# A change to a kernel

A Trainium2 kernel in raw Bass. Each change is traced through the code before it is run; then its result is given, and at the end why.

## The inputs

From the reference program:

~~~python
D_MODEL = 1024
BATCH = 1
SEQ = 512
DEPTH = 1
HEAD_DIM = 64
DSA_HEADS = 8
DIFF_HEADS = 4
DIFF_DIM = 64
IDX_HEADS = 8
IDX_DIM = 64
TOPK_MAX = 256
D_FF = 4 * D_MODEL
ROPE_THETA = 10000.0
EPS = 1e-6
Q_BLOCK = 128
NEG = -1e30
DSA_W = DSA_HEADS * HEAD_DIM
DIFF_W = DIFF_HEADS * 2 * DIFF_DIM
MIX_W = DSA_W + DIFF_W
IN_SIZES = (DSA_W, DSA_W, DSA_W,
            IDX_HEADS * IDX_DIM, IDX_DIM, IDX_HEADS,
            DIFF_W, DIFF_W, DIFF_W)
IN_COLS = int(sum(IN_SIZES))
SPLIT_POINTS = tuple(int(v) for v in np.cumsum(IN_SIZES)[:-1])
f32 = jnp.float32
N_HEADS_ATTN = 8
N_KV_HEADS = 2
HEAD_DIM_ATTN = 64
ATTN_GROUP = N_HEADS_ATTN // N_KV_HEADS
WINDOW = 128
ATTN_BLOCK = WINDOW
N_REL_BUCKETS = 32
REL_MAX_DISTANCE = 128
N_HEADS_MLSTM = 4
HEAD_DIM_MLSTM = 128
MLSTM_CHUNK = 64
CONV_WIDTH = 5
ATTN_Q_W = N_HEADS_ATTN * HEAD_DIM_ATTN
ATTN_KV_W = N_KV_HEADS * HEAD_DIM_ATTN
MLSTM_W = N_HEADS_MLSTM * HEAD_DIM_MLSTM
MLSTM_GATE_W = 2 * 2 * N_HEADS_MLSTM
def setup_inputs(seed=0):
    out = dict(first_inputs(seed))
    for name, value in second_inputs(seed + 1).items():
        if name != "x":
            out[name + "_2"] = value
    return out
def setup_inputs(seed=0):
    import zlib
    import numpy as np
    out = dict(_drawn_inputs(seed))
    spreads = {}
    factors = {'g_post_mix': 2.721,
     'g_pre_mlp': 2.857,
     'g_post_mlp': 2.903,
     'lambda_q1': 8.0,
     'norm1_g_2': 8.0,
     'attn_q_gain_2': 8.0,
     'attn_k_gain_2': 8.0,
     'attn_sink_2': 8.0,
     'rel_bias_table_2': 2.926,
     'mlstm_conv_b_2': 64.0,
     'mlstm_out_gain_2': 8.0,
     'merge_b_2': 8.0,
     'norm2_g_2': 4.714,
     'b_router_group_2': 5.27,
     'b_router_expert_2': 7.163}
    for name, (base, spread) in spreads.items():
        noise = np.random.default_rng([zlib.crc32(name.encode()), seed]).standard_normal(out[name].shape)
        drawn = base * np.exp(spread * noise) if base else spread * noise
        out[name] = __import__('jax').numpy.asarray(drawn.astype(out[name].dtype))
    for name, factor in factors.items():
        out[name] = (out[name] * factor).astype(out[name].dtype)
    return out
~~~

## The kernel

This version passes the check below. Parts that the changes do not touch are left out, as marked.

~~~python
import math
from contextlib import ExitStack
import numpy as np
import concourse.bass as bass
from concourse import mybir
F32 = mybir.dt.float32
I32 = mybir.dt.int32
ALU = mybir.AluOpType
ACT = mybir.ActivationFunctionType
AX = mybir.AxisListType
P = 128
D = 1024
SEQ = 512
NT = SEQ // P
KT = D // P
# ... lines 16 to 25 left out
CONV = 5
DM = 128
MROWS = 36
NE, NG, EPG = 32, 4, 8
BLK = 64
NBLK = -(-SEQ // BLK)
N_SMALL = 15
MAXJOBS = 2 * SEQ // BLK
ROUND = 1.5 * 2.0 ** 23
FIXED = 3
DOUBLE_AT = (6, 12, 18, 24)
DOUBLES = len(DOUBLE_AT)
STATIC = NE + DOUBLES
BLOCKS = STATIC + MAXJOBS + 2
# ... lines 40 to 52 left out
def build(nc, io, out):
    ctx = ExitStack()
    with ctx:
        def sb(name, shape, dt=F32):
            return ctx.enter_context(nc.sbuf_tensor(name, shape, dt))
        def sem(name):
            return ctx.enter_context(nc.semaphore(name))
        ps = ctx.enter_context(nc.psum_tensor("ps", [P, 8, 512], F32))
        W = sb("W", [P, 8 * 4096 + 8 * 516])
# ... lines 62 to 65 left out
        hT = W[:, 7 * 4096:8 * 4096].rearrange("p (k t) -> p k t", k=KT)
        mix = sb("mix", [P, NT, D])
        yT = sb("yT", [P, KT, SEQ])
        cbuf = W[:, 8 * 4096:]
        stage = sb("stage", [P, 2, D])
        smb = sb("smb", [P, 4, 512])
        ptb = sb("ptb", [P, 2, 512])
        gb = sb("gb", [P, D])
        ident = sb("ident", [P, P])
        cmask = sb("cmask", [P, 512])
# ... lines 76 to 82 stand in the diff
            a = cur[0]
            cur[0] += n
            assert cur[0] <= 640
            return small[:, a:a + n]
        ss, std, rstd = col(16), col(16), col(16)
# ... lines 88 to 151 left out
        WO_FINAL = (19, 20, 21, 22)
# ... lines 153 to 169 left out
        wmask = smb[0:8, 2, :]
        bline = smb[0:8, 3, :]
        colsb = gw[3].rearrange("p (q i r) -> p q i r", q=3, i=NT)
# ... lines 173 to 180 stand in the diff
        convb = sb("convb", [P, 8])
        gateb = sb("gateb", [P, 16])
        sink = sb("sink", [P, 8])
        gqk = sb("gqk", [P, 2])
        mergeb = sb("mergeb", [P, 16])
# ... lines 186 to 193 stand in the diff
        lg = cbuf[:, 0:NT * (NG + NE)].rearrange("p (i c) -> p i c", i=NT)
        msel = cbuf[:, 256:256 + 3 * NT * NE].rearrange("p (q i e) -> p q i e", q=3, i=NT)
        both_rows = cbuf[:, 256 + 2 * NT * NE:256 + 3 * NT * NE]
        sums = cbuf[:, 640:640 + 4 * NE].rearrange("p (q e) -> p q e", q=4)
        third_and_pair = cbuf[:, 576:896].rearrange("p (q z) -> p q z", q=2)[:, :, 0:NE]
        r_pick = cbuf[:, 768:1024].rearrange("p (c i e) -> p c i e", c=2, i=NT)
        wpos = sb("wpos", [P, 2, NT])
        tokid = sb("tokid", [P, 2, NT])
        iot = sb("iot", [P, P])
        idcol = sb("idcol", [BLK, 4], I32)
        tables = cmask[0:1, 0:MAXJOBS + NE].bitcast(I32)
        jobs, placed = tables[:, 0:MAXJOBS], tables[:, MAXJOBS:]
        njobs = sb("njobs", [1, 1], I32)
# ... lines 207 to 209 left out
        def work(*shape):
            n = int(np.prod(shape))
            a = rcur[0]
            rcur[0] += n
            assert rcur[0] <= 1024
            v = rtw[:, a:a + n]
            names = "abc"[:len(shape)]
            if len(shape) == 1:
                return v
            return v.rearrange(f"p ({' '.join(names)}) -> p {' '.join(names)}", **dict(zip(names, shape)))
# ... lines 220 to 223 left out
        r_sel = work(NT, EPG, NG)
        r_rank = work(NT, NE)
# ... lines 226 to 241 stand in the diff
        hidT = yTw[:, 1536:1792].rearrange("p (k t) -> p k t", k=4)
        slot_weight = yTw[64:128, 3200:3200 + BLOCKS]
        sgate, hid = yTw[64:128, 1920:2432], yTw[64:128, 2688:3200]
        row_ids = small[0:BLK, cur[0]:cur[0] + BLOCKS].bitcast(I32)
        id_work = small[0:BLK, cur[0] + BLOCKS:cur[0] + 2 * BLOCKS]
# ... lines 247 to 280 left out
        dv = sem("dv")
        ac = sem("ac")
        sumsq_done, std_done = sem("sumsq_done"), sem("std_done")
        turn_src, turn_done, turn_evac = sem("turn_src"), sem("turn_done"), sem("turn_evac")
# ... lines 285 to 293 left out
        y_done, x_ready = sem("y_done"), sem("x_ready")
# ... lines 295 to 312 left out
        gate_prod, gate_kept, gate_read = sem("gate_prod"), sem("gate_kept"), sem("gate_read")
# ... lines 314 to 320 stand in the diff
        wu_load = [sem(f"wu_load{s}") for s in range(3)]
# ... lines 322 to 325 left out
        EXPERT = ("xt", "xT", "gu", "silu", "hid", "ht", "hT", "down", "ys")
        ex = {n: sem(f"ex_{n}") for n in EXPERT}
# ... lines 328 to 338 left out
        for chunk, dst in ((4, qaT), (5, kaT)):
# ... lines 340 to 351 left out
        C_GATES = b + 1
# ... lines 353 to 398 left out
        M1 = units[N_UNITS1]["m"]
# ... lines 400 to 410 left out
        for half in range(2):
# ... lines 412 to 447 left out
        T_PRE, T_MIX, T_MLP, T_N1, T_BR, T_N2 = range(6)
        NORM = {T_PRE: 0, T_MLP: 1, T_N1: 2, T_N2: 3}
        def turn_bank(n, i, half):
            if n in (T_MIX, T_MLP):
                return 2 + half
            if n == T_PRE:
                return (2 * i + half) % 7
            if n == T_BR:
                return i
            return (2 * i + half) % 4
        TURNS1 = [(T_MIX, 0), (T_MIX, 1), (T_MIX, 2), (T_MLP, 0), (T_MIX, 3), (T_MLP, 1), (T_MLP, 2), (T_MLP, 3)]
        def turned_by(n, i):
            if n in (T_MIX, T_MLP):
                return 8 + sum(len(turned_halves(a)) for a, _ in TURNS1[:TURNS1.index((n, i)) + 1])
            return {T_PRE: 0, T_N1: 20, T_BR: 28, T_N2: 32}[n] + len(turned_halves(n)) * (i + 1)
# ... lines 463 to 472 left out
        def _(sp):
            for i in range(NT):
                sp.dma_start(x[:, i, :], io["x"][0, i * P:(i + 1) * P, :]).then_inc(x_load[i], 16)
            def load(c, src):
# ... lines 477 to 479 left out
                dst = kv_view(c) if c == C_GATES else ring_view(c, k, n)
# ... lines 481 to 550 left out
            sp.wait_ge(turn_evac, turned_by(T_BR, NT - 1))
# ... lines 552 to 558 left out
            sp.dma_start(views[1][1 - first], source[1 - first][1]).then_inc(loads[1 - first][1], 16)
# ... lines 560 to 569 stand in the diff
            sp.dma_start(views[2][1], source[1][2]).then_inc(wu_load[2], 16)
            sp.wait_ge(idT_done, 2)
            sp.dma_start(views[2][2], source[2][2]).then_inc(wd_load[2], 16)
            sp.wait_ge(job_ready, 1)
            for q in range(FIXED, NE):
                at = next(b for r, b in ORDER if r == q) - FIXED
                which = sp.value_load(placed[0:1, at:at + 1], min_val=0, max_val=NE - 1)
                sp.wait_ge(ex["gu"], last_of(q - 3) + 1)
                for j in range(2):
                    sp.dma_start(views[q % 3][j], source[j][which]).then_inc(loads[j][q % 3], 16)
                sp.wait_ge(ex["down"], last_of(q - 3) + 1)
# ... lines 581 to 599 left out
        def _(pool):
            step = [0]
            def then(ins):
                step[0] += 1
                ins.then_inc(zero_ready, 1)
                pool.wait_ge(zero_ready, step[0])
# ... lines 606 to 637 left out
            def gate_w_sums(c):
# ... lines 639 to 650 left out
                pool.tensor_tensor(s1_, a11, a21, ALU.subtract).then_inc(w_sums, 1)
# ... lines 652 to 664 left out
            pool.wait_ge(hsum_done, 8)
# ... lines 666 to 672 stand in the diff
            pool.wait_ge(u_done, 1)
# ... lines 674 to 676 left out
            then(pool.memset(allone, 1.0))
# ... lines 678 to 683 stand in the diff
            out_sum("M1", wo_b(0, 0), wo_b(1, 1), ALU.add)
            out_sum("M6", wo_b(0, 0), wo_b(0, 1), ALU.add)
            pool.wait_ge(ids_ready, 1)
            for s in range(2):
                pool.wait_ge(h_store[s], 16 * (NT // 2))
            def gather_tokens(s):
                pool.sem_inc(fetches, 1)
                pool.indirect_dma_start(out=xs[0:BLK, s, :], out_offset=None, in_=h_dram,
                                        in_offset=bass.IndirectOffsetOnAxis(ap=idcol[:, s:s + 1], axis=0),
                                        bounds_check=SEQ - 1, oob_is_err=False).then_inc(gather[s], 16)
            nth = [0]
            def index_column(col_, b):
                nth[0] += 1
                pool.tensor_copy(idcol[:, col_:col_ + 1], row_ids[:, b:b + 1]).then_inc(idcol_ready, 1)
# ... lines 698 to 730 left out
            with pool.If(n > 0):
                with pool.Fori(0, n) as j:
                    pool.wait_ge(ex["xt"], j + (STATIC + 2))
                    pool.tensor_copy(idcol[:, 0:1], row_ids[:, bass.ds(j + (STATIC + 2), 1)]).then_inc(idcol_ready, 1)
                    pool.wait_ge(idcol_ready, j * 2 + (base + 1))
                    gather_tokens(0)
                    pool.wait_ge(ex["ys"], j + (STATIC + 1))
                    pool.tensor_copy(idcol[:, 2:3], row_ids[:, bass.ds(j + STATIC, 1)]).then_inc(idcol_ready, 1)
# ... lines 739 to 742 left out
        def _(pe):
            free_when = {}
            def take(*banks):
                for b in banks:
                    if b in free_when:
                        pe.wait_ge(*free_when.pop(b))
            pe.wait_ge(const_ready, 2)
# ... lines 750 to 757 stand in the diff
                    else:
                        pe.wait_ge(mnorm_done, i + 1)
                    for half in turned_halves(n):
                        b = turn_bank(n, i, half)
                        take(b)
                        for k in range(4):
                            f = (4 * half + k) * P
                            t = src[:, i, f:f + P] if src is not None else stage[:, i % 2, f:f + P]
# ... lines 766 to 772 stand in the diff
                    pe.wait_ge(ring_load[c % 2], 16 * (c // 2 + 1))
                    chunk_seen[0] = c
            def group(bank, wait, value):
                take(bank)
                free_when[bank] = (wait, value)
            pe.wait_ge(x_load[1], 32)
            pe.transpose(ps[:, 7, 0:KT], vec_rows[0:KT], ident[0:KT, 0:KT]).then_inc(vecs_done, 1)
# ... lines 780 to 782 left out
            pe.transpose(ps[:, 7, P:P + N_VECS], vec_rows, ident[0:N_VECS, 0:N_VECS]).then_inc(vecs_done, 1)
            free_when[7] = (vecs_taken, 2)
            turn(T_PRE, [2, 3])
            pe.wait_ge(turn_evac, 8)
# ... lines 787 to 892 left out
            for a in range(N_STEPS + 3):
# ... lines 894 to 901 left out
                if piece(a):
                    g, part = piece(a)
# ... lines 904 to 1263 left out
            for name in WO[:6]:
                wo_product(name)
# ... lines 1266 to 1293 stand in the diff
            pe.wait_ge(masks_ready, 1)
            pe.wait_ge(sel_ready, 1)
# ... lines 1296 to 1316 stand in the diff
                ins.then_inc(ex["xt"], 1)
            wviews = [[expert_w[s][j].rearrange("p (k n) -> p k n", k=k) for j, k in enumerate((8, 8, 4))] for s in range(3)]
            def gate_up(s, w, ks=range(KT)):
# ... lines 1320 to 1323 left out
                if KT - 1 in ks:
                    ins.then_inc(ex["gu"], 1)
                return ins
            def turn_hidden():
# ... lines 1328 to 1330 left out
                ins.then_inc(ex["ht"], 1)
            def down(s):
# ... lines 1333 to 1336 left out
                ins.then_inc(ex["down"], 1)
            def turn_rows(n):
                pe.wait_ge(ex["hid"], n + 1)
                turn_hidden()
            def block_down(n):
                q, _ = ORDER[n]
                pe.wait_ge(ex["hT"], n + 1)
                pe.wait_ge(wd_load[q % 3], 16 * (q // 3 + 1))
                if n:
                    pe.wait_ge(ex["ys"], n)
# ... lines 1347 to 1353 stand in the diff
                pe.wait_ge(wg_load[q % 3], 16 * (q // 3 + 1))
                pe.wait_ge(wu_load[q % 3], 16 * (q // 3 + 1))
                if n == LAST_IN_0:
                    gate_up(s, q % 3, range(4)).then_inc(ov["half_free"], 1)
# ... lines 1358 to 1363 stand in the diff
                    block_down(n - 1)
                turn_rows(n)
            block_down(STATIC - 1)
            pe.wait_ge(job_ready, 1)
            n = pe.value_load(njobs[0:1, 0:1], min_val=0, max_val=MAXJOBS)
            with pe.If(n > 0):
                with pe.Fori(0, n) as j:
                    pe.wait_ge(ex["xT"], j + (STATIC + 1))
# ... lines 1372 to 1383 left out
        def _(act):
            steps = [0]
            def then(ins):
                steps[0] += 1
                ins.then_inc(ac, 1)
                act.wait_ge(ac, steps[0])
# ... lines 1390 to 1392 left out
            def norm(n, i):
                q = 4 * NORM[n] + i
                if n == T_PRE:
                    act.wait_ge(x_load[i], 32 if i == 1 else 16)
                else:
                    act.wait_ge(x_ready, WO_FINAL[i] if n == T_N2 else {T_MLP: 0, T_N1: 4}[n] + i + 1)
                sumsq(scratch if n == T_MLP else ptb[:, :, :], x[:, i, :].rearrange("p (a b) -> p a b", a=2), ss[:, q:q + 1], sumsq_done, q + 1)
                act.activation(std[:, q:q + 1], ss[:, q:q + 1], ACT.Sqrt, bias=epsc[:, 0:1], scale=1.0 / D
                               ).then_inc(std_done, 1)
# ... lines 1402 to 1417 left out
            for name, pattern in VECS[1:]:
                src = io[name][0].rearrange(pattern, p=P)
# ... lines 1420 to 1434 left out
            def dense1(g):
                kind, _, _, dst = G1[g]
# ... lines 1437 to 1539 left out
            def dense(n):
# ... lines 1541 to 1544 left out
                src = ps[:, bank, :]
# ... lines 1546 to 1676 left out
            for c in (2, 3):
# ... lines 1678 to 1680 left out
                gate_sigmoids(c, False)
# ... lines 1682 to 1688 stand in the diff
            def take_half(i, half):
                act.wait_ge(turn_done, turned_by(T_N2, i) - 1 + half)
                act.activation(hT[:, 4 * half:4 * half + 4, i * P:(i + 1) * P],
                               ps[:, turn_bank(T_N2, i, half), :].rearrange("p (k t) -> p k t", k=4), ACT.Copy
# ... lines 1693 to 1726 stand in the diff
            def rows(n, s):
                act.wait_ge(ex["down"], n)
                act.activation(ys[0:64, s, 0:512], ps[0:64, 4, :], ACT.Copy)
                act.activation(ys[0:64, s, 512:1024], ps[64:128, 4, :], ACT.Copy).then_inc(ex["ys"], 1)
# ... lines 1731 to 1736 stand in the diff
                    rows(n, (n - 1) % 2)
            act.wait_ge(job_ready, 1)
# ... lines 1739 to 1745 left out
        def _(dve):
            steps = [0]
            def then(ins):
                steps[0] += 1
                ins.then_inc(dv, 1)
                dve.wait_ge(dv, steps[0])
            def bc(col_, n):
                return col_.unsqueeze(len(col_.shape)).broadcast_to(list(col_.shape) + [n])
            turned = [0]
            def take_turned(n, i, halves=None, taken=1):
                for half in halves or turned_halves(n):
                    g = turned[0]
                    turned[0] += 1
                    dve.wait_ge(turn_done, g + 1)
                    src = ps[:, turn_bank(n, i, half), :].rearrange("p (k t) -> p k t", k=4)
                    dst = (yT if n == T_BR else hT)[:, 4 * half:4 * half + 4, i * P:(i + 1) * P]
                    if n == T_BR:
                        then(dve.tensor_tensor(dst, src, bc(gcol[:, 4, 4:8], P), ALU.mult))
                        dve.tensor_tensor(dst, dst, sigT[:, :, i * P:(i + 1) * P], ALU.mult).then_inc(turn_evac, 1)
                    else:
                        gi = {T_PRE: 0, T_MIX: 1, T_MLP: 2, T_N1: 3}[n]
                        dve.tensor_tensor(dst, src, bc(gcol[:, gi, 4 * half:4 * half + 4], P), ALU.mult
                                          ).then_inc(turn_evac, taken)
            def norm_stage(n, i):
                q = 4 * NORM[n] + i
# ... lines 1771 to 1779 stand in the diff
                                             in1=gb[:, :].rearrange("p (q k) -> p q k", k=KT),
# ... lines 1781 to 1784 left out
            def norm(n):
                for a in range(NT + 1):
                    if a < NT:
                        norm_stage(n, a)
                    if a >= 1:
                        take_turned(n, a - 1)
            def add_normed(e, n, i):
# ... lines 1792 to 1801 left out
                dve.tensor_tensor(x[:, i, :], x[:, i, :], st, ALU.add).then_inc(x_ready, 1)
            dve.wait_ge(const_ready, 2)
            dve.wait_ge(vecs_done, 1)
            dve.tensor_copy(gcol[:, 0, :], ps[:, 7, 0:8]).then_inc(vecs_taken, 1)
# ... lines 1806 to 1813 left out
            for i in (2, 3):
                take_turned(T_PRE, i, range(1), 2)
# ... lines 1816 to 1822 stand in the diff
            dve.wait_ge(vecs_taken, 2)
# ... lines 1824 to 1828 left out
            dve.sem_inc(lam_dot, 1)
# ... lines 1830 to 1843 left out
            def dense1(g):
                kind, _, _, dst = G1[g]
# ... lines 1846 to 2046 left out
            s1, acc, both, spare = (smb[:, n, :] for n in range(4))
# ... lines 2048 to 2263 left out
            def head_sum(r):
# ... lines 2265 to 2273 left out
                for b_ in range(2):
                    dst = mix[:, 2 * b_:2 * b_ + 2, at]
# ... lines 2276 to 2363 left out
            def wo_post(name, t):
                n = WO.index(name)
                dve.wait_ge(y_done, 16 + 2 * n + t + 1)
                if n:
                    dve.wait_ge(x_ready, 8 + 2 * (n - 1) + t + 1)
                for pair, half, op in goes_to[name]:
                    at = x[:, 2 * pair + t, half * 512:(half + 1) * 512]
                    ins = dve.tensor_tensor(at, at, ps[:, wo_bank[name] + t, :], op)
                ins.then_inc(x_ready, 1)
            for name in WO[:5]:
                for t in range(2):
# ... lines 2375 to 2386 stand in the diff
            dve.tensor_scalar(block_start, iot[:, 0:BLOCKS], float(BLK), None, ALU.mult)
            then(dve.tensor_scalar(r_place, iot[:, 0:8], -64.0, None, ALU.add))
# ... lines 2389 to 2395 stand in the diff
                then(dve.tensor_reduce(out_max, vals, AX.X, ALU.max))
                then(dve.tensor_tensor(eq, vals, bc(out_max, n), ALU.is_equal))
# ... lines 2398 to 2402 left out
            dve.tensor_tensor(r_gd, gl, bc(r_gm, NG), ALU.subtract).then_inc(r_exp, 1)
# ... lines 2404 to 2408 left out
            dve.wait_ge(route_act, 5)
            dve.tensor_tensor(r_dv, r_v2, r_v1, ALU.subtract).then_inc(r_exp, 1)
# ... lines 2411 to 2415 left out
            both = msel[:, 2, :, :]
            dve.tensor_tensor(both, msel[:, 0, :, :], msel[:, 1, :, :], ALU.add).then_inc(sel_ready, 1)
# ... lines 2418 to 2421 left out
            dve.wait_ge(route_act, 6)
# ... lines 2423 to 2426 left out
            then(dve.tensor_tensor(wpos[:, 0, :], r_low, r_gm, ALU.mult))
# ... lines 2428 to 2433 stand in the diff
            then(dve.tensor_reduce(r_ov, more, AX.X, ALU.add))
            rest = slice(FIXED, NE)
            then(dve.tensor_scalar(r_one, r_ov[:, rest], 1.0, None, ALU.is_equal))
            then(dve.tensor_tensor_scan(r_ord, allone[:, rest], r_one, 0.0, ALU.mult, ALU.add))
# ... lines 2438 to 2454 stand in the diff
                                          in1=ranks, op0=ALU.mult, op1=ALU.add))
            then(dve.scalar_tensor_tensor(out=over, in0=ranks, scalar=float(BLK),
# ... lines 2457 to 2464 left out
            for c in range(2):
                four = slice(NT * c, NT * (c + 1))
# ... lines 2467 to 2504 stand in the diff
                    ins = dve.tensor_copy(xsT[:, s, 4 * half:4 * half + 4, :],
                                          ps[:, half, 0:4 * 96].rearrange("p (k t) -> p k t", k=4)[:, :, 0:BLK])
                ins.then_inc(ex["xT"], 1)
# ... lines 2508 to 2524 stand in the diff
                with dve.Fori(0, n) as j:
# ... lines 2526 to 2548 left out
def kernel(**inputs):
# ... lines 2550 to 2552 left out
    arrays, io = {}, {}
    given = {name: np.ascontiguousarray(inputs[name]) for name in _INS}
    for name, a in {**given, **shape_constants()}.items():
        arrays[f"in_{name}"] = a
        io[name] = nc.dram_tensor(f"in_{name}", a.shape, mybir.dt.from_np(a.dtype), kind="ExternalInput").ap()
# ... lines 2558 to 2561 left out
~~~

## The check

Each version is built for the chip and then run in the instruction-level simulator with its race detector on. The run must end, and the outputs must be finite and agree with the reference within bounds. A version can fail by a data race, a semaphore race, a deadlock, NaN or inf, wrong values, a read of memory that it has not written, or a refusal by the build. The simulator fills memory that was never written with NaN and refuses most reads of bytes that still belong to an earlier tile.

## Change 1, to the kernel above

~~~diff
--- before.py
+++ after.py
@@ -76,7 +76,7 @@
         fmask = sb("fmask", [P, P])
         rope = yT[:, 0:2, :]
         ones = sb("ones", [P, P])
-        gcol = sb("gcol", [P, 6, 8])
+        gcol = sb("gcol", [P, 7, 8])
         small = sb("small", [P, 640])
         cur = [0]
         def col(n):
@@ -173,8 +173,8 @@
         COL_ROWS = (0, 1, 3)
         VECS = (("g_pre_mix", "(k p) -> k p"), ("g_pre_mlp", "(k p) -> k p"), ("norm1_g_2", "(k p) -> k p"),
                 ("mlstm_out_gain_2", "h p -> h p"), ("g_diff_sub", "(k p) -> k p"), ("mlstm_conv_b_2", "(k p) -> k p"),
-                ("merge_b_2", "(k p) -> k p"), ("mlstm_conv_w_2", "w (k p) -> (w k) p"))
-        N_VECS = 3 * KT + 4 + 1 + 8 + 16 + 8 * CONV
+                ("merge_b_2", "(k p) -> k p"), ("mlstm_conv_w_2", "w (k p) -> (w k) p"), ("norm2_g_2", "(k p) -> k p"))
+        N_VECS = 3 * KT + 4 + 1 + 8 + 16 + 8 * CONV + KT
         vec_rows = mix[0:N_VECS, 1, 0:P]
         mden = sb("mden", [P, 4, 4])
         convw = sb("convw", [P, 8, CONV])
@@ -186,8 +186,9 @@
         btab = sb("btab", [NE, 8])
         yTw = yT[:, :, :].rearrange("p a b -> p (a b)")
         late = 3456
-        wr = smb[:, 0, 0:KT * (NG + NE)].rearrange("p (k e) -> p k e", k=KT)
-        lgT = smb[0:NG + NE, 1, :]
+        wr = smb[:, 0, :].rearrange("p (k e) -> p k e", k=KT)
+        halves_sum = yTw[0:64 + NG + NE, late + 2 * P:late + 2 * P + NG + NE]
+        lgT = smb[0:64 + NG + NE, 1, :]
         ltri = yTw[:, late:late + P]
         allone = yTw[:, late + P:late + 2 * P]
         br = sb("br", [P, NG + NE])
@@ -226,16 +227,14 @@
         r_ov, r_cum, block_start = work(NE), work(NE), work(BLOCKS)
         r_two, r_jobs, r_near, r_far = (work(NE) for _ in range(4))
         r_one, r_ord, r_neg, r_move = (work(NE - FIXED) for _ in range(4))
+        r_first, r_at, r_col = work(2 * NT), work(2, NE), work(2)
         more = cbuf[:, 1088:1088 + NE * (NBLK - 1)].rearrange("p (e k) -> p e k", e=NE)
-        j_ex = smb[0:1, 3, 0:MAXJOBS]
         r_rows = work(2, NT)
         r_blk, r_slot = work(2 * NT), work(2 * NT)
         place_hot = cbuf[:, 1312:1312 + 2 * NT * BLK].rearrange("p (n r) -> p n r", n=2 * NT)
-        block_tok = cbuf[:, 1280 + 2 * NT * P:1280 + 2 * NT * (P + BLOCKS)].rearrange("p (n b) -> p n b", n=2 * NT)
-        block_weight = cbuf[:, 1280 + 2 * NT * (P + BLOCKS):1280 + 2 * NT * (P + 2 * BLOCKS)].rearrange("p (n b) -> p n b", n=2 * NT)
-        j_le = smb[0:1, 2, 0:MAXJOBS * NE].rearrange("p (j e) -> p j e", e=NE)
-        q_ex = smb[0:1, 3, 64:64 + NE - FIXED]
-        q_is = yTw[0:1, 1800:1800 + (NE - FIXED) ** 2].rearrange("p (q e) -> p q e", e=NE - FIXED)
+        tok_weight = cbuf[:, 2304:2304 + 4 * NT * BLOCKS].rearrange("p (n b) -> p n b", n=2 * NT)
+        block_tok, block_weight = tok_weight[:, :, 0:BLOCKS], tok_weight[:, :, BLOCKS:]
+        first_hot = cbuf[:, 3200:3200 + 2 * NT * BLK].rearrange("p (n r) -> p n r", n=2 * NT)
         xs = mix[:, 0:2, :]
         ys = mix[:, 2:4, :]
         xsT = yTw[:, 0:16 * BLK].rearrange("p (s k t) -> p s k t", s=2, k=KT)
@@ -314,7 +313,9 @@
         logits_done, r_exp, route_act = sem("logits_done"), sem("r_exp"), sem("route_act")
         h_store = [sem(f"h_store{s}") for s in range(2)]
         sel_ready, rank_done, slots_ready = sem("sel_ready"), sem("rank_done"), sem("slots_ready")
-        wr_load, masks_ready = sem("wr_load"), sem("masks_ready")
+        wr_load, wr_scaled, masks_ready = sem("wr_load"), sem("wr_scaled"), sem("masks_ready")
+        last_taken, first_ready = sem("last_taken"), sem("first_ready")
+        table_cols, table_rows, weights_ready = sem("table_cols"), sem("table_rows"), sem("weights_ready")
         fetches = sem("fetches")
         idT_done, ids_ready, job_ready = sem("idT_done"), sem("ids_ready"), sem("job_ready")
         wg_load = [sem(f"wg_load{s}") for s in range(3)]
@@ -560,10 +561,11 @@
             sp.dma_start(views[1][first], source[first][1]).then_inc(loads[first][1], 16)
             sp.wait_ge(y_done, 18 + 2 * WO.index("M7"))
             sp.dma_start(views[1][2], source[2][1]).then_inc(loads[2][1], 16)
-            sp.wait_ge(x_ready, WO_FINAL[-1])
             for i in range(NT):
+                sp.wait_ge(x_ready, WO_FINAL[i])
                 sp.dma_start(out[0, i * P:(i + 1) * P, :], x[:, i, :]).then_inc(out_store, 16)
             sp.wait_ge(turn_src, 4 * NORM[T_N2] + NT)
+            sp.wait_ge(turn_done, turned_by(T_N2, NT - 1))
             sp.wait_ge(out_store, 16 * NT)
             sp.dma_start(views[2][0], source[0][2]).then_inc(wg_load[2], 16)
             sp.wait_ge(logits_done, 5)
@@ -666,7 +668,7 @@
             pool.wait_ge(gate_prod, 20)
             pool.dma_start(gb[:, :], io["norm2_g_2"].partition_broadcast(P).rearrange("p o d -> p (o d)")).then_inc(gb_load, 16)
             for dst, name in ((wr[:, :, 0:NG], "w_router_group_2"), (wr[:, :, NG:NG + NE], "w_router_expert_2")):
-                pool.dma_start(dst, io[name][0].rearrange("(p k) e -> p k e", p=P), allow_slow_non_contiguous=True
+                pool.dma_start(dst, io[name][0].rearrange("(k p) e -> p k e", p=P), allow_slow_non_contiguous=True
                                ).then_inc(wr_load, 16)
             def out_sum(name, a, b, op):
                 pool.tensor_tensor(wo_bsum[name], a, b, op).then_inc(w_sums, 1)
@@ -678,6 +680,13 @@
             then(pool.memset(ltri, 0.0))
             pool.affine_select(out=ltri, in_=ltri, compare_op=ALU.is_ge, fill=1.0,
                                base=0, pattern=[[-1, P]], channel_multiplier=1).then_inc(masks_ready, 1)
+            nall = NG + NE
+            rows_ = slice(0, 64 + nall)
+            pool.tensor_tensor(halves_sum, ident[rows_, 0:nall], ident[rows_, 64:64 + nall], ALU.add)
+            pool.memset(wr[:, :, nall:], 0.0)
+            pool.wait_ge(wr_load, 32)
+            pool.tensor_tensor(wr[:, :, 0:nall], wr[:, :, 0:nall], gcol[:, 6, :].unsqueeze(2).broadcast_to([P, KT, nall]), ALU.mult
+                               ).then_inc(wr_scaled, 1)
             pool.wait_ge(ring_load[(C_WO2 + 1) % 2], 16 * ((C_WO2 + 1) // 2 + 1))
             out_sum("M3", wo_b(0, 1), wo_b(1, 1), ALU.subtract)
             out_sum("M7", wo_b(1, 0), wo_b(1, 1), ALU.add)
@@ -750,8 +759,10 @@
             turns = [0]
             def turn(n, tiles=range(NT)):
                 for i in tiles:
-                    src = (mix if n in (T_MIX, T_BR) else None)
-                    if n in NORM:
+                    src = mix if n in (T_MIX, T_BR) else x if n == T_N2 else None
+                    if n == T_N2:
+                        pe.wait_ge(x_ready, WO_FINAL[i])
+                    elif n in NORM:
                         pe.wait_ge(turn_src, 4 * NORM[n] + i + 1)
                     elif n == T_MIX:
                         pe.wait_ge(o_evac, i + 1)
@@ -766,7 +777,7 @@
                             ins = pe.transpose(ps[:, b, k * P:(k + 1) * P], t, ident[:, :])
                         ins.then_inc(turn_done, 1)
                         turns[0] += 1
-                        free_when[b] = (turn_evac, turns[0])
+                        free_when[b] = (last_taken, half + 1) if (n, i) == (T_N2, NT - 1) else (turn_evac, turns[0])
             chunk_seen = [-1]
             def use_chunk(c):
                 if c != chunk_seen[0]:
@@ -1266,28 +1277,34 @@
             wo_product("M6", [0])
             turn(T_N2, [0])
             wo_product("M6", [1])
-            turn(T_N2, [1])
-            pe.wait_ge(wr_load, 32)
-            take(5)
+            turn(T_N2, [1, 2, 3])
+            pe.wait_ge(wr_scaled, 1)
+            nall = NG + NE
             def logits(i):
-                pe.wait_ge(turn_evac, turned_by(T_N2, i))
-                for k in range(KT):
-                    ins = pe.matmul(ps[0:NG + NE, 5 + 2 * (i % 2), 0:P], wr[:, k, :], hT[:, k, i * P:(i + 1) * P],
-                                    start=(k == 0), stop=(k == KT - 1))
+                bank = 5 + 2 * (i % 2)
+                if i < 2:
+                    take(bank)
+                else:
+                    pe.wait_ge(route_act, i - 1)
+                if i < NT - 1:
+                    pe.wait_ge(turn_evac, turned_by(T_N2, i))
+                else:
+                    pe.wait_ge(last_taken, 2)
+                for k in range(4):
+                    for part in range(2):
+                        n = nall if part else 64
+                        ins = pe.matmul(ps[64 * part:64 * part + n, bank, 0:P], wr[:, 4 * part + k, 0:n],
+                                        hT[:, 4 * part + k, i * P:(i + 1) * P], start=(k == 0), stop=(k == 3))
                 ins.then_inc(logits_done, 1)
             def logits_back(i):
                 pe.wait_ge(route_act, i + 1)
-                return pe.transpose(ps[:, 4, i * (NG + NE):(i + 1) * (NG + NE)], lgT[:, i * P:(i + 1) * P],
-                                    ident[0:NG + NE, 0:NG + NE])
+                return pe.matmul(ps[:, 4, i * nall:(i + 1) * nall], lgT[:, i * P:(i + 1) * P], halves_sum, start=True, stop=True)
             logits(0)
-            turn(T_N2, [2])
-            take(7)
             logits(1)
-            turn(T_N2, [3])
             take(4, 6)
             logits_back(0)
+            logits(2)
             logits_back(1)
-            logits(2)
             logits(3)
             logits_back(2)
             logits_back(3).then_inc(logits_done, 1)
@@ -1296,21 +1313,27 @@
             pe.matmul(ps[:, 5, 0:NT * NE], ltri, both_rows[:, 0:NT * NE], start=True, stop=False)
             pe.matmul(ps[:, 5, NE:2 * NE], allone, both_rows[:, 0:NE], start=False, stop=False)
             pe.wait_ge(sel_ready, 2)
-            pe.matmul(ps[:, 5, 2 * NE:4 * NE], allone, sums[:, 0:2, :], start=False, stop=True)
+            pe.matmul(ps[:, 5, 2 * NE:4 * NE], allone, sums[:, 0:2, :], start=False, stop=True).then_inc(rank_done, 1)
             pe.matmul(ps[:, 7, 0:NE], allone, sums[:, 2, :], start=True, stop=True).then_inc(rank_done, 1)
-            for c in range(2):
-                pe.wait_ge(slots_ready, c + 1)
-                for n in range(NT * c, NT * (c + 1)):
-                    ins = pe.matmul(ps[0:BLK, 6, 0:BLOCKS], place_hot[:, n, :], block_tok[:, n, :],
-                                    start=(n == 0), stop=(n == 2 * NT - 1))
+            take(3)
+            pe.wait_ge(first_ready, 1)
+            for e in range(2):
+                for i in range(NT):
+                    ins = pe.matmul(ps[0:BLK, 3, 2 * e:2 * e + 2], first_hot[:, 2 * i + e, :], tokid[:, :, i],
+                                    start=(i == 0), stop=(i == NT - 1))
             ins.then_inc(idT_done, 1)
-            pe.wait_ge(slots_ready, 3)
-            for n in range(2 * NT):
-                ins = pe.matmul(ps[64:128, 7, 0:BLOCKS], place_hot[:, n, :], block_weight[:, n, :],
-                                start=(n == 0), stop=(n == 2 * NT - 1))
-            ins.then_inc(idT_done, 1)
-            pe.wait_ge(ids_ready, 2)
-            take(0, 1, 2, 3)
+            pe.wait_ge(table_cols, 1)
+            for n in range(2):
+                ins = pe.transpose(ps[:, 3, P * (n + 1):P * (n + 2)], r_col[:, n:n + 1].broadcast_to([P, P]), ident[:, :])
+            ins.then_inc(table_rows, 1)
+            take(0, 1, 2)
+            def all_slots():
+                for c in range(2):
+                    pe.wait_ge(slots_ready, c + 1)
+                    for n in range(NT * c, NT * (c + 1)):
+                        ins = pe.matmul(ps[0:BLK, 6, 0:2 * BLOCKS], place_hot[:, n, :], tok_weight[:, n, :],
+                                        start=(n == 0), stop=(n == 2 * NT - 1))
+                ins.then_inc(idT_done, 1)
             def turn_tokens(s):
                 for k in range(KT):
                     ins = pe.transpose(ps[:, k // 4, (k % 4) * 96:(k % 4 + 1) * 96], xs[0:96, s, k * P:(k + 1) * P], ident[0:96, 0:96])
@@ -1347,7 +1370,6 @@
                 down(q % 3)
             pe.wait_ge(gather[0], 16)
             turn_tokens(0)
-            pe.wait_ge(route_act, 7)
             for n, (q, _) in enumerate(ORDER):
                 s = n % 2
                 pe.wait_ge(ex["xT"], n + 1)
@@ -1358,6 +1380,8 @@
                     gate_up(s, q % 3, range(4, KT))
                 else:
                     gate_up(s, q % 3)
+                if n == 0:
+                    all_slots()
                 pe.wait_ge(gather[1 - s], 16 * ((n + 1) // 2 + 1))
                 turn_tokens(1 - s)
                 if n:
@@ -1682,7 +1706,7 @@
                 gate_sigmoids(c, True)
             def logits_copy(t):
                 act.wait_ge(logits_done, t + 1)
-                act.activation(lgT[:, t * P:(t + 1) * P], ps[0:NG + NE, 5 + 2 * (t % 2), 0:P], ACT.Copy).then_inc(route_act, 1)
+                act.activation(lgT[:, t * P:(t + 1) * P], ps[0:64 + NG + NE, 5 + 2 * (t % 2), 0:P], ACT.Copy).then_inc(route_act, 1)
             def keep_row(i):
                 act.wait_ge(turn_src, 4 * NORM[T_N2] + i + 1)
                 act.dma_start(h_dram[i * P:(i + 1) * P, :], stage[:, i % 2, :]).then_inc(h_store[i % 2], 16)
@@ -1693,34 +1717,35 @@
                                ).then_inc(turn_evac, 1)
             then(act.activation(std[:, 4 * NORM[T_N2]:4 * NORM[T_N2] + 1], epsc[:, 0:1], ACT.Sqrt))
             norm(T_N2, 0)
+            norm(T_N2, 1)
             keep_row(0)
-            norm(T_N2, 1)
+            norm(T_N2, 2)
             take_half(0, 0)
             take_half(0, 1)
-            norm(T_N2, 2)
             keep_row(1)
-            norm(T_N2, 3)
             take_half(1, 0)
             take_half(1, 1)
-            keep_row(2)
-            logits_copy(0)
+            norm(T_N2, 3)
             take_half(2, 0)
             take_half(2, 1)
-            logits_copy(1)
+            logits_copy(0)
+            keep_row(2)
+            for t in range(1, NT):
+                logits_copy(t)
             keep_row(3)
-            take_half(3, 0)
-            take_half(3, 1)
-            for t in range(2, NT):
-                logits_copy(t)
             for n in range(2):
                 act.wait_ge(r_exp, n + 1)
                 if n == 0:
                     act.activation(r_ge, r_gd, ACT.Exp).then_inc(route_act, 1)
                 else:
                     act.activation(r_x2, r_dv, ACT.Exp).then_inc(route_act, 1)
-            act.wait_ge(ex["xt"], 1)
-            act.activation(xsT[:, 0, 4:8, :], ps[:, 1, 0:4 * 96].rearrange("p (k t) -> p k t", k=4)[:, :, 0:BLK], ACT.Copy
-                           ).then_inc(route_act, 1)
+            def first_tokens(n):
+                act.wait_ge(ex["xt"], n + 1)
+                for half in range(2):
+                    ins = act.activation(xsT[:, n, 4 * half:4 * half + 4, :],
+                                         ps[:, half, 0:4 * 96].rearrange("p (k t) -> p k t", k=4)[:, :, 0:BLK], ACT.Copy)
+                ins.then_inc(ex["xT"], 1)
+            first_tokens(0)
             def hidden_silu(n):
                 act.wait_ge(ex["gu"], n)
                 act.activation(sgate, ps[0:64, 2, :], ACT.Silu).then_inc(ex["silu"], 1)
@@ -1731,6 +1756,10 @@
             for n in range(STATIC + 1):
                 if n < STATIC:
                     hidden_silu(n + 1)
+                if n == 0:
+                    act.wait_ge(idT_done, 2)
+                    act.activation(slot_weight, ps[0:BLK, 6, BLOCKS:2 * BLOCKS], ACT.Copy).then_inc(weights_ready, 1)
+                    first_tokens(1)
                 if n:
                     if n > 2:
                         act.wait_ge(rows_out, 16 * (n - 2))
@@ -1771,9 +1800,10 @@
                 dve.wait_ge(std_done, q + 1)
                 then(dve.reciprocal(rstd[:, q:q + 1], std[:, q:q + 1]))
                 if i >= 2:
-                    dve.wait_ge(turn_done, turned_by(n, i - 2))
                     if n == T_N2:
                         dve.wait_ge(h_store[i % 2], 16 * (i // 2))
+                    else:
+                        dve.wait_ge(turn_done, turned_by(n, i - 2))
                 if n == T_N2:
                     dve.scalar_tensor_tensor(out=stage[:, i % 2, :].rearrange("p (k q) -> p q k", k=KT),
                                              in0=x[:, i, :].rearrange("p (q k) -> p q k", k=KT), scalar=rstd[:, q:q + 1],
@@ -1816,7 +1846,8 @@
                 turned[0] += 1
             dve.wait_ge(vecs_done, 2)
             for dst, at, n in ((gcol[:, 2, :], 8, 8), (gcol[:, 3, :], 16, 8), (gcol[:, 4, 4:8], 24, 4),
-                               (gcol[:, 5, 0:1], 28, 1), (convb[:, :], 29, 8), (mergeb[:, :], 37, 16)):
+                               (gcol[:, 5, 0:1], 28, 1), (convb[:, :], 29, 8), (mergeb[:, :], 37, 16),
+                               (gcol[:, 6, :], 53 + 8 * CONV, KT)):
                 dve.tensor_copy(dst, ps[:, 7, P + at:P + at + n])
             dve.tensor_copy(convw[:, :, :], ps[:, 7, P + 53:P + 53 + 8 * CONV].rearrange("p (w k) -> p k w", w=CONV)
                             ).then_inc(vecs_taken, 1)
@@ -2375,12 +2406,16 @@
                     wo_post(name, t)
             dve.wait_ge(gb_load, 48)
             wo_post("M1", 0)
+            wo_post("M1", 1)
             norm_stage(T_N2, 0)
-            wo_post("M1", 1)
             wo_post("M6", 0)
             norm_stage(T_N2, 1)
             wo_post("M6", 1)
             norm_stage(T_N2, 2)
+            for half in range(2):
+                dve.wait_ge(turn_done, turned_by(T_N2, NT - 1) - 1 + half)
+                dve.tensor_copy(hT[:, 4 * half:4 * half + 4, (NT - 1) * P:],
+                                ps[:, turn_bank(T_N2, NT - 1, half), :].rearrange("p (k t) -> p k t", k=4)).then_inc(last_taken, 1)
             norm_stage(T_N2, 3)
             dve.memset(r_two[:, 0:FIXED], 0.0)
             dve.tensor_copy(r_near[:, 0:FIXED], iot[:, 0:FIXED])
@@ -2389,7 +2424,8 @@
             dve.wait_ge(logits_done, 5)
             nall = NG + NE
             then(dve.tensor_tensor(lg[:, :, :], ps[:, 4, 0:NT * nall].rearrange("p (i c) -> p i c", i=NT),
-                                   br[:, :].unsqueeze(1).broadcast_to([P, NT, nall]), ALU.add))
+                                   bc(rstd[:, 4 * NORM[T_N2]:4 * NORM[T_N2] + NT], nall), ALU.mult))
+            then(dve.tensor_tensor(lg[:, :, :], lg[:, :, :], br[:, :].unsqueeze(1).broadcast_to([P, NT, nall]), ALU.add))
             gl = lg[:, :, 0:NG]
             el = lg[:, :, NG:nall].rearrange("p i (g e) -> p i e g", g=NG)
             def first_best(vals, n, out_max, eq, low, out_hot):
@@ -2428,6 +2464,15 @@
             then(dve.tensor_tensor(wpos[:, 1, :], wpos[:, 0, :], r_x2, ALU.mult))
             dve.wait_ge(masks_ready, 1)
             dve.wait_ge(rank_done, 1)
+            ranks = ps[:, 5, 0:NT * NE].rearrange("p (i e) -> p i e", i=NT)
+            then(dve.scalar_tensor_tensor(out=r_first.rearrange("p (i e) -> p i e", i=NT), in0=ranks[:, :, 0:2], scalar=1.0,
+                                          in1=both[:, :, 0:2], op0=ALU.add, op1=ALU.mult))
+            dve.tensor_tensor(first_hot, bc(r_first, BLK), iot[:, 1:BLK + 1].unsqueeze(1).broadcast_to([P, 2 * NT, BLK]),
+                              ALU.is_equal).then_inc(first_ready, 1)
+            dve.wait_ge(rank_done, 2)
+            def token_ids(dst, src, work_):
+                then(dve.tensor_scalar(work_, src, float(-SEQ), float(-SEQ), ALU.is_ge, ALU.mult))
+                return dve.scalar_tensor_tensor(out=dst, in0=src, scalar=float(2 * SEQ), in1=work_, op0=ALU.add, op1=ALU.add)
             cnt = ps[:, 7, 0:NE]
             then(dve.tensor_tensor(more, bc(cnt, NBLK - 1), block_start[:, 1:NBLK].unsqueeze(1).broadcast_to([P, NE, NBLK - 1]),
                                    ALU.is_gt))
@@ -2438,17 +2483,23 @@
             then(dve.scalar_tensor_tensor(out=r_two[:, rest], in0=r_ord, scalar=float(DOUBLES), in1=r_one, op0=ALU.is_le, op1=ALU.mult))
             then(dve.tensor_tensor(r_jobs, r_ov, r_two, ALU.subtract))
             dve.tensor_tensor_scan(r_cum, allone[:, 0:NE], r_jobs, 0.0, ALU.mult, ALU.add)
+            dve.wait_ge(idT_done, 1)
+            token_ids(idcol[:, 0:2], ps[0:BLK, 3, 0:4].rearrange("p (e c) -> p e c", c=2)[:, :, 0], id_work[:, 0:2]).then_inc(ids_ready, 1)
             then(dve.scalar_tensor_tensor(out=r_neg, in0=r_ord, scalar=r_ord[:, NE - FIXED - 1:NE - FIXED], in1=iot[:, 0:NE - FIXED],
                                           op0=ALU.subtract, op1=ALU.subtract))
             then(dve.scalar_tensor_tensor(out=r_move, in0=r_ord, scalar=-1.0, in1=r_neg, op0=ALU.add, op1=ALU.add))
             then(dve.tensor_tensor(r_move, r_move, r_one, ALU.mult))
-            dve.scalar_tensor_tensor(out=r_near[:, rest], in0=r_move, scalar=float(FIXED), in1=r_neg, op0=ALU.add, op1=ALU.subtract)
+            then(dve.scalar_tensor_tensor(out=r_near[:, rest], in0=r_move, scalar=float(FIXED), in1=r_neg, op0=ALU.add, op1=ALU.subtract))
+            row_no = tokid[:, 0, 0:1]
+            dve.tensor_scalar(r_at[:, 1], r_cum, row_no, float(2 * SEQ), ALU.subtract, ALU.is_le)
+            then(dve.tensor_scalar(r_at[:, 0], r_near, row_no, float(2 * SEQ), ALU.subtract, ALU.is_equal))
+            then(dve.tensor_tensor(r_at[:, 0], r_at[:, 0], iot[:, 0:NE], ALU.mult))
+            dve.tensor_reduce(r_col, r_at, AX.X, ALU.add).then_inc(table_cols, 1)
             then(dve.scalar_tensor_tensor(out=r_far, in0=r_cum, scalar=float(DOUBLES), in1=r_jobs, op0=ALU.add, op1=ALU.subtract))
             then(dve.scalar_tensor_tensor(out=r_ord, in0=r_ord, scalar=-1.0, in1=r_far[:, rest], op0=ALU.add, op1=ALU.subtract))
             then(dve.tensor_tensor(r_ord, r_ord, r_two[:, rest], ALU.mult))
             then(dve.tensor_tensor(r_far[:, rest], r_far[:, rest], r_ord, ALU.add))
             then(dve.scalar_tensor_tensor(out=r_far, in0=r_far, scalar=float(NE - 1), in1=r_near, op0=ALU.add, op1=ALU.subtract))
-            ranks = ps[:, 5, 0:NT * NE].rearrange("p (i e) -> p i e", i=NT)
             over = both
             dve.tensor_scalar(r_far, r_far, float(BLK), None, ALU.mult)
             then(dve.scalar_tensor_tensor(out=r_rank, in0=r_near.unsqueeze(1).broadcast_to([P, NT, NE]), scalar=float(BLK),
@@ -2467,38 +2518,17 @@
                 at = block_tok[:, four, :]
                 then(dve.tensor_tensor(at, bc(r_blk[:, four], BLOCKS), iot[:, 0:BLOCKS].unsqueeze(1).broadcast_to([P, NT, BLOCKS]),
                                        ALU.is_equal))
+                then(dve.tensor_tensor(block_weight[:, four, :], at, bc(wpos[:, c, :], BLOCKS), ALU.mult))
                 dve.tensor_tensor(at, at, bc(tokid[:, c, :], BLOCKS), ALU.mult)
                 dve.tensor_tensor(place_hot[:, four, :], bc(r_slot[:, four], BLK),
                                   iot[:, 0:BLK].unsqueeze(1).broadcast_to([P, NT, BLK]), ALU.is_equal).then_inc(slots_ready, 1)
-            for c in range(2):
-                four = slice(NT * c, NT * (c + 1))
-                at = block_weight[:, four, :]
-                then(dve.tensor_tensor(at, bc(r_blk[:, four], BLOCKS), iot[:, 0:BLOCKS].unsqueeze(1).broadcast_to([P, NT, BLOCKS]),
-                                       ALU.is_equal))
-                ins = dve.tensor_tensor(at, at, bc(wpos[:, c, :], BLOCKS), ALU.mult)
-            ins.then_inc(slots_ready, 1)
-            dve.wait_ge(idT_done, 1)
-            def token_ids(dst, a, n):
-                then(dve.tensor_scalar(id_work[:, a:a + n], ps[0:BLK, 6, a:a + n], float(-SEQ), float(-SEQ), ALU.is_ge, ALU.mult))
-                return dve.scalar_tensor_tensor(out=dst, in0=ps[0:BLK, 6, a:a + n], scalar=float(2 * SEQ), in1=id_work[:, a:a + n],
-                                                op0=ALU.add, op1=ALU.add)
-            token_ids(idcol[:, 0:2], 0, 2).then_inc(ids_ready, 1)
-            token_ids(row_ids[:, 2:BLOCKS], 2, BLOCKS - 2)
-            dve.tensor_copy(row_ids[:, 0:2], idcol[:, 0:2]).then_inc(ids_ready, 1)
+            then(dve.tensor_copy(njobs[:, :], r_cum[0:1, NE - 1:NE]))
+            dve.wait_ge(table_rows, 1)
+            dve.tensor_copy(placed[:, 0:NE - FIXED], ps[0:1, 3, P + FIXED:P + NE])
+            then(dve.tensor_scalar(jobs, ps[0:1, 3, 2 * P:2 * P + MAXJOBS], float(NE - 1), None, ALU.min))
+            dve.sem_inc(job_ready, 1)
             dve.wait_ge(idT_done, 2)
-            then(dve.tensor_copy(slot_weight, ps[64:128, 7, 0:BLOCKS]))
-            then(dve.tensor_copy(njobs[:, :], r_cum[0:1, NE - 1:NE]))
-            then(dve.tensor_tensor(j_le, r_cum[0:1, :].unsqueeze(1).broadcast_to([1, MAXJOBS, NE]),
-                                   bc(iot[0:1, 0:MAXJOBS], NE), ALU.is_le))
-            then(dve.tensor_reduce(j_ex, j_le, AX.X, ALU.add))
-            then(dve.tensor_scalar(j_ex, j_ex, float(NE - 1), None, ALU.min))
-            then(dve.tensor_copy(jobs, j_ex))
-            others = [1, NE - FIXED, NE - FIXED]
-            then(dve.tensor_tensor(q_is, r_near[0:1, rest].unsqueeze(1).broadcast_to(others), bc(iot[0:1, rest], NE - FIXED), ALU.is_equal))
-            then(dve.tensor_tensor(q_is, q_is, iot[0:1, rest].unsqueeze(1).broadcast_to(others), ALU.mult))
-            then(dve.tensor_reduce(q_ex, q_is, AX.X, ALU.add))
-            then(dve.tensor_copy(placed[:, 0:NE - FIXED], q_ex))
-            dve.sem_inc(job_ready, 1)
+            token_ids(row_ids, ps[0:BLK, 6, 0:BLOCKS], id_work).then_inc(ids_ready, 1)
             def turned_tokens(s, n):
                 dve.wait_ge(ex["xt"], n)
                 for half in range(2):
@@ -2508,17 +2538,18 @@
             def hidden(e, b):
                 dve.wait_ge(ex["silu"], e + 1)
                 dve.wait_ge(ex["gu"], e + 1)
+                if b == slice(0, 1):
+                    dve.wait_ge(weights_ready, 1)
                 dve.scalar_tensor_tensor(out=hid.rearrange("r (k p) -> r p k", k=4), in0=sgate.rearrange("r (p k) -> r p k", k=4),
                                          scalar=slot_weight[:, b], in1=ps[64:128, 2, :].rearrange("r (p k) -> r p k", k=4),
                                          op0=ALU.mult, op1=ALU.mult).then_inc(ex["hid"], 1)
             def turned_hidden(n):
                 dve.wait_ge(ex["ht"], n)
                 dve.tensor_copy(hidT, ps[:, 6, 0:256].rearrange("p (k t) -> p k t", k=4)).then_inc(ex["hT"], 1)
-            dve.wait_ge(ex["xt"], 1)
-            dve.tensor_copy(xsT[:, 0, 0:4, :], ps[:, 0, 0:4 * 96].rearrange("p (k t) -> p k t", k=4)[:, :, 0:BLK]).then_inc(ex["xT"], 1)
             for n, (_, b) in enumerate(ORDER):
                 hidden(n, slice(b, b + 1))
-                turned_tokens(1 - n % 2, n + 2)
+                if n:
+                    turned_tokens(1 - n % 2, n + 2)
                 turned_hidden(n + 1)
             n = dve.value_load(njobs[0:1, 0:1], min_val=0, max_val=MAXJOBS)
             with dve.If(n > 0):
~~~

### Trace

1. The hunks, in order.
   - `gcol` goes to 7 rows. `VECS` and `N_VECS` gain `norm2_g_2`.
   - `wr` becomes 8x64, `lgT` takes 100 partitions, and `halves_sum` is new at `yTw` 3712..3748.
   - `r_first`, `r_at`, `r_col`, `tok_weight` and `first_hot` are new. The `j_*` and `q_*` views are removed.
   - Seven semaphores are added.
   - SP stores each `x` tile at `WO_FINAL[i]` and adds a `turn_done` wait.
   - Pool scales `wr`. The PE turns raw `x`.
   - Logits are split over two partition halves.
   - `rank_done` becomes two increments. First ids and tables go through bank 3, slots through bank 6.
   - ACT is reordered and takes the first tokens and `slot_weight`.
   - DVE takes the last turned tile, applies `rstd` and builds the tables.

2. Vector rows: 24+4+1+8+16+40 = 93, and 101 with the new eight. `gcol[:, 6, :]` reads 53+40 = 93..101, the rows of the last `VECS` entry. Bank 7 columns end at 128+101 = 229. The wait before the second vector transpose is in lines left out. This closes as far as printed.

3. Is the new router algebra right? `hT[:, k, tok]` holds `x[k*128+p]`, since `t = src[:, i, f:f+P]`. `wr` is loaded with `(k p) e -> p k e`, and `gcol[:, 6, k]` at p is `g[k*128+p]`. DVE multiplies by `rstd[:, 12:16]` before adding `br`. All indices agree.

4. Are rows 36..63 of `lgT` clean? Part 0 has n=64, and `wr[:, :, 36:]` is memset before the in-place multiply that posts `wr_scaled`, so those outputs are zero. `halves_sum` row r, column c is one for r=c and for r=64+c, so the K=100 product adds both halves. Part 0 covers quadrants 0 and 1, part 1 quadrants 2 and 3. By the Trainium skill's PSUM page the accumulate bits clear per bank and quadrant, so the interleaved starts do not disturb each other. `wr_load` reaches 32 from two DMAs before Pool multiplies.

5. Does the T_N2 order hang?
   - DVE posts M1 (19, 20), stage 0, M6 t=0 (21), stage 1, M6 t=1 (22), stage 2, last halves, stage 3.
   - ACT norm 1 needs 20, and `keep_row(0)` needs `turn_src` 13. Norm 2 needs 21, norm 3 needs 22. Each is reached without a later ACT item.
   - PE turn 2 takes banks 0, 1 at `turn_evac` 33, 34. Turn 3 takes banks 2, 3 at 35, 36, from `take_half(1, ..)`.
   - DVE waits `turn_done` 39 and 40. `logits(2)` waits `turn_evac` 38, `logits(3)` waits `last_taken` 2.
   - `logits_copy(1)` follows `keep_row(2)`, which needs only stage 2.
   
   No cycle.

6. Removed wait on `turn_done` for `stage`: the PE now reads `x`, so only the row store reads `stage[:, i % 2]`, and stage 2 waits `h_store[0]` 16. SP overwrites weight slot 2 after `turn_src` 16, `turn_done` 40 and `out_store` 64, which cover DVE, PE and the output DMA.

7. Bank reuse in logits: tile 2 rewrites bank 5 after `route_act` 1, tile 3 rewrites bank 7 after `route_act` 2. The four copies bring `route_act` to 4, then the exponentials make 5 and 6, as DVE expects.

8. First ids. `r_first` = (rank+1)*both, matched against 1..64, so unselected rows match nothing. `first_hot` index 2i+e agrees on both engines. Its range 3200..3712 lies inside 4128, beyond `tok_weight` at 2304..3168. An empty slot sums to 0 and decodes to 512, which the bounds check skips; otherwise tok-1024 decodes to tok. DVE reads bank 3 before posting `table_cols`, and only then does the PE write there again.

9. Tables. With `row_no` = p-1024, consistent with that decoding, `r_cum - row_no <= 1024` means `r_cum <= p`, as `j_le` did, and the equality gives `r_near == p`. The transpose of a broadcast column puts `r_col[n]` in row 0, column n. `placed` takes 3..31 from column 131, `jobs` takes 16 from 256 with the min. The `r_near` write has `then` before it is read. The scratch grows by 8+64+2 = 74 floats under `rcur[0] <= 1024`. Printed entries come to about 716; the rest is left out.

10. Expert loop. ACT posts `ex["xT"]` 1; the PE does `gate_up`, `all_slots`, then `turn_tokens(1)` over banks 0, 1, which ACT has read. DVE skips its turn at n=0, so ACT supplies 2 and DVE 3 onward. `all_slots` waits for `slots_ready` 2, which DVE posts without needing `idT_done` 2. SP's `idT_done` 2 load of `views[2][2]` comes after the last `tok_weight` and `place_hot` reads. `job_ready` no longer needs that value. No cycle.

11. Bank 6 after `idT_done` 2: ACT reads `ps[0:BLK, 6, BLOCKS:2 * BLOCKS]` and DVE reads `ps[0:BLK, 6, 0:BLOCKS]` in `token_ids`. Does anything order them? DVE waits `weights_ready` only in `hidden(0)`, after its reads, and ACT waits for no DVE increment in between. The two reads are unordered, in quadrants 0 and 1 of one bank. The Trainium skill's PSUM page counts reads by two engines on one bank and quadrant at once as a collision. No byte is written, so this is no ordinary data race. A detector of bank conflicts that includes reads would stop here. The hazard remains open.

12. Writes to bank 6 afterwards: `turn_hidden` waits `ex["hid"]` 1, which follows DVE's `token_ids` and `weights_ready` 1. Both readers are finished, so write against read closes.

13. Weighing: values, counts and waits agree throughout. The one open item is the unordered pair of reads on bank 6, which touches disjoint columns and corrupts no data in program terms. The riskiest write, the reuse of bank 6 by `turn_hidden`, is closed by `dve.wait_ge(weights_ready, 1)`. The forecast is a pass, with a bank conflict on bank 6 as the main alternative.

Verdict before the run: it passes the check (chance of passing: 68 in 100).

### Result

The version failed with a data race.

~~~text
PsumBankConflict: PSUM bank conflict (core 0): Activation READ(ps) and the earlier DVE READ(ps) both use PSUM bank 6, partitions 0-31, and nothing orders them: the earlier instruction is DVE instruction #1324 and engine Activation is only synchronized with DVE instructions through #1320.
Prior Instruction I-10704 : DVE TensorScalarPtr wait:S[idT_done]>=2 out=[dt.float32@small_set+559:[[640, 64], [1, 54]]] in=[dt.float32@ps_set+3072:[[4096, 64], [1, 54]], -512, -512] op0=AluOpType.is_ge reverse0=False op1=AluOpType.mult reverse1=False apply_transpose=False is_tensor_scalar_addr=False is_scalar_tensor_tensor=False is_tensor_tensor_scan=False negate_second_output=False  update:S[dv]++1
Current Instruction I-7813 : ACT Activation wait:S[idT_done]>=2 out=[dt.float32@yT_set+265344:[[4096, 64], [1, 54]]] in=[dt.float32@ps_set+3126:[[4096, 64], [1, 54]], 0, 1, 0] func=ActivationFunctionType.Copy  update:S[weights_ready]++1
~~~

## Trying a fix

Step 11 found this fault: DVE #1324 (I-10704) in `token_ids` and ACT's I-7813 both read bank 6, partitions 0-31, after only `idT_done` 2; ACT is synchronized through #1320. ACT must wait for `ids_ready` 2, posted by DVE's last read there.

~~~diff
--- before.py
+++ after.py
@@ -1759,4 +1759,5 @@
                 if n == 0:
                     act.wait_ge(idT_done, 2)
+                    act.wait_ge(ids_ready, 2)
                     act.activation(slot_weight, ps[0:BLK, 6, BLOCKS:2 * BLOCKS], ACT.Copy).then_inc(weights_ready, 1)
                     first_tokens(1)
~~~

Both `token_ids` reads precede `ids_ready` 2, so the ACT copy starts after them. DVE reaches that increment without `weights_ready`; the PE needs only `ex["xT"]` 1 for `all_slots`, which ACT posts earlier, so no cycle appears. The printed code raises `ids_ready` exactly twice. The remaining risk is a second fault that the conflict hid, such as a later bank reuse or a left-out user of the scratch. A pass is more likely than not. Chance of passing: 83 in 100.

The patched version passed the check.

The pass confirms that `act.wait_ge(ids_ready, 2)` orders the two reads; the patched version was not run on a chip. It cures the fault. It gives up the overlap of ACT's weight copy and `first_tokens(1)` with `token_ids`. A `weights_ready` wait in DVE before those reads would serve too. The forecast's "needs only" is false: `all_slots` also has `pe.wait_ge(slots_ready, c + 1)`.

## Why change 1 failed

The Trainium skill's PSUM page gives the rule: two engines may not use one bank and 32-partition quadrant at once, reads included. Before the change DVE did both evacuations, from banks 6 and 7.

A run on a chip can go wrong too: overlapping reads collide even at disjoint columns, mostly with wrong data. Whether these two would overlap there was not run.

The trace in hindsight. Step 11 found the exact pair, bank and quadrants and left the hazard open. Step 13 then made the wrong call: "touches disjoint columns and corrupts no data in program terms". Step 11's "A detector of bank conflicts that includes reads would stop here" led there, by leaving open whether the check counts reads. Step 13's "waits agree throughout" is false as well, since the wait between the two reads was missing. Step 1 miscounts: the diff adds six semaphores, not seven (`wr_scaled`, `last_taken`, `first_ready`, `table_cols`, `table_rows`, `weights_ready`); the failure does not turn on this.

The result files this conflict as a data race, which the wording of the stated check does not spell out, but the page that step 11 had named already counts reads against reads. The two printed `idT_done` waits at 2, with `weights_ready` awaited only in `hidden`, showed before the run that neither order was forced. Step 13 is right that `dve.wait_ge(weights_ready, 1)` helps to close the later PE write of step 12, but that line does not order the two reads, so it was no support for a pass.

These recounts hold: 93 and 101 vector rows, 716 printed scratch floats, `tok_weight` at 2304 to 3168.

To carry over. When a change packs two results into one PSUM bank and gives their evacuation to two engines, look for something that orders the two reads wherever they share a bank and a 32-partition quadrant; disjoint columns and a shared producer semaphore do not order them.
